# A change to a kernel

A Trainium2 kernel in Tile. Each change is traced through the code before it is run; then its result is given, and at the end why.

## The inputs

From the reference program:

~~~python
D_MODEL = 2048
BATCH = 1
SEQ = 256
DEPTH = 1
HEAD_DIM = 128
ATTN_WIDTH = D_MODEL // 2
N_ATTN_HEADS = ATTN_WIDTH // HEAD_DIM
CONV_WIDTH = D_MODEL - ATTN_WIDTH
CONV_K = 3
IN_WIDTH = 3 * ATTN_WIDTH + 3 * CONV_WIDTH
D_FF = ((8 * D_MODEL // 3 + 255) // 256) * 256
N_MOD = 9
Q_BLOCK = 128
FFN_RES = 0.5
EPS = 1e-6
kernel_name = "hymba_stickbreak_shortconv_macaron_adaln"
_drawn_inputs = setup_inputs
def setup_inputs(seed: int = 0) -> dict:
    key = jax.random.key(seed)
    ks = jax.random.split(key, 13)
    f32 = jnp.float32
    def nrm(k, shape, scale):
        return jax.random.normal(k, shape, f32) * scale
    return {
        "x": nrm(ks[0], (BATCH, SEQ, D_MODEL), 1.0),
        "c": nrm(ks[1], (BATCH, D_MODEL), 1.0),
        "w_ada": nrm(ks[2], (DEPTH, D_MODEL, N_MOD * D_MODEL), 0.5 * D_MODEL ** -0.5),
        "b_ada": nrm(ks[3], (DEPTH, N_MOD * D_MODEL), 0.02),
        "w1_gu": nrm(ks[4], (DEPTH, D_MODEL, 2 * D_FF), D_MODEL ** -0.5),
        "w1_down": nrm(ks[5], (DEPTH, D_FF, D_MODEL), D_FF ** -0.5),
        "w_in": nrm(ks[6], (DEPTH, D_MODEL, IN_WIDTH), D_MODEL ** -0.5),
        "q_norm_w": 1.0 + nrm(ks[7], (DEPTH, HEAD_DIM), 0.02),
        "k_norm_w": 1.0 + nrm(ks[8], (DEPTH, HEAD_DIM), 0.02),
        "conv_w": nrm(ks[9], (DEPTH, CONV_K, CONV_WIDTH), CONV_K ** -0.5),
        "w_out": nrm(ks[10], (DEPTH, D_MODEL, D_MODEL), D_MODEL ** -0.5),
        "w2_gu": nrm(ks[11], (DEPTH, D_MODEL, 2 * D_FF), D_MODEL ** -0.5),
        "w2_down": nrm(ks[12], (DEPTH, D_FF, D_MODEL), D_FF ** -0.5),
    }
def setup_inputs(seed=0):
    import zlib
    import numpy as np
    out = dict(_drawn_inputs(seed))
    spreads = {}
    factors = {'q_norm_w': 28.813, 'k_norm_w': 25.244}
    for name, (base, spread) in spreads.items():
        noise = np.random.default_rng([zlib.crc32(name.encode()), seed]).standard_normal(out[name].shape)
        drawn = base * np.exp(spread * noise) if base else spread * noise
        out[name] = __import__('jax').numpy.asarray(drawn.astype(out[name].dtype))
    for name, factor in factors.items():
        out[name] = (out[name] * factor).astype(out[name].dtype)
    return out
~~~

## The kernel

This version passes the check below. Parts that the changes do not touch are left out, as marked.

~~~python
import math
from collections import deque
from contextlib import ExitStack
import concourse.bass as bass
import concourse.tile as tile
from concourse import mybir
from concourse._compat import with_exitstack
from concourse.masks import make_identity
F32 = mybir.dt.float32
F32R = mybir.dt.float32r
AF = mybir.ActivationFunctionType
ALU = mybir.AluOpType
AX = mybir.AxisListType
P = 128
T = 256
D = 2048
KD = D // P
FF = 5632
H = 8
HD = 128
# ... lines 21 to 28 stand in the diff
        self.tc, self.nc = tc, tc.nc
        self.x, self.c, self.out = x[0], c, out[0]
        self.w_ada, self.b_ada = w_ada[0], b_ada
        self.w1_gu, self.w1_down, self.w2_gu, self.w2_down = w1_gu[0], w1_down[0], w2_gu[0], w2_down[0]
        self.w_in, self.w_out = w_in[0], w_out[0]
        self.qn_w, self.kn_w, self.conv_w = q_norm_w, k_norm_w, conv_w[0]
        pool = lambda name, bufs, **kw: ctx.enter_context(tc.tile_pool(name=name, bufs=bufs, **kw))
        self.const = pool("const", 1)
# ... lines 37 to 43 stand in the diff
        self.psM = pool("psM", 2, space=bass.MemoryType.PSUM)
        self.n = 0
        self.later = deque()
    def nm(self, s):
        self.n += 1
        return f"{s}_{self.n}"
    def tmp(self):
        return self.t2.tile([P, 520], F32, tag="t2", name=self.nm("t2"))
    def misc(self):
        return self.psM.tile([P, 512], F32, tag="m", name=self.nm("m"))
    def acc(self):
        return self.psA.tile([P, 2, 512], F32, tag="acc", name=self.nm("acc"))
    def bigt(self, dt=F32R):
        return self.big.tile([P, 4, 2, T], dt, tag="big", name=self.nm("big"))
    def tiny(self, w=8, tag="tiny"):
        return self.small.tile([P, w], F32, tag=f"{tag}{w}", name=self.nm(tag))
    def constants(self):
        nc = self.nc
        self.ident = self.const.tile([P, P], F32, name="ident")
        make_identity(nc, self.ident)
        self.ones = self.const.tile([P, P], F32, name="ones")
        nc.vector.memset(self.ones, 1.0)
        self.epsb = self.const.tile([P, 1], F32, name="epsb")
        nc.vector.memset(self.epsb, EPS)
        self.later_keys = self.const.tile([P, P], F32, name="later_keys")
        nc.gpsimd.memset(self.later_keys, 1.0)
        nc.gpsimd.affine_select(out=self.later_keys, in_=self.later_keys, compare_op=ALU.is_gt, fill=0.0,
                                base=0, pattern=[[-1, P]], channel_multiplier=1)
        self.causal = self.const.tile([P, 384], F32, name="causal")
        nc.gpsimd.memset(self.causal, 0.0)
# ... lines 74 to 94 stand in the diff
        vec = self.const.tile([P, 186], F32, name="vec")
        nc.vector.tensor_copy(vec[:, 0:58], ps[:, 0:58])
        nc.vector.tensor_copy(vec[:, 58:186], ps[:, P:2 * P])
        self.b_lo, self.b_hi = vec[:, 58:186], vec[:, 16:32]
        self.convw = vec[:, 32:56].rearrange("p (k j) -> p k j", j=8)
        self.qw, self.kw = vec[:, 56:57], vec[:, 57:58]
        self.cact = self.const.tile([P, 16], F32, name="cact")
        nc.scalar.activation(self.cact, vec[:, 0:16], AF.Silu)
        self.kws = self.const.tile([P, 1], F32, name="kws")
        nc.vector.tensor_scalar_mul(self.kws, self.kw, 1.0 / math.sqrt(HD))
        self.mod = self.const.tile([P, 144], F32, name="mod")
    def ada_entries(self, sec, post):
        out = []
        state = {}
        def make(k):
            def fn(raw):
                nc = self.nc
                raw = raw.rearrange("p a b -> p (a b)")
                if k == 0:
                    state["acc"] = self.const.tile([P, D], F32, tag="ada", name=self.nm("ada"))
                    nc.vector.tensor_scalar_mul(state["acc"], raw, self.cact[:, 0:1])
                else:
                    nc.vector.scalar_tensor_tensor(state["acc"], raw, self.cact[:, k:k + 1], state["acc"],
                                                   op0=ALU.mult, op1=ALU.add)
                if k == KD - 1:
                    self.ada_sum(sec, state["acc"], post)
            return fn
        for k in range(KD):
# ... lines 123 to 150 stand in the diff
        for e in self.later:
            e[0] -= 1
        for e in due:
            e[1]()
# ... lines 155 to 192 stand in the diff
            for kk in range(2):
                for i in range(2):
                    cs = slice((2 * pr + i) * P, (2 * pr + i + 1) * P)
                    o = accs[pr][:, i, :]
                    nc.tensor.matmul(o, hi[:, kk, cs], rhs[kk].rearrange("p a t -> p (a t)"),
                                     start=first and kk == 0, stop=False)
                    nc.tensor.matmul(o[:, 0:T], lo[:, kk, cs], rhs[kk][:, 0, :],
                                     start=False, stop=last and kk == 1)
    def group_T(self, w, rows, c0, rhs_of, finish, before=None):
        state = {}
        out = []
        nu = len(rows)
        def make(u):
            def cons(h, hi, lo):
                first, last = u == 0 and h == 0, u == nu - 1 and h == 1
                if before is not None:
                    before(2 * u + h)
                if first:
                    state["accs"] = [self.acc(), self.acc()]
                self.mm_T(state["accs"], hi, lo, [rhs_of(4 * u + 2 * h + kk) for kk in range(2)], first, last)
                if last:
                    for pr in range(2):
                        finish(pr, state["accs"][pr])
            return cons
        for u in range(nu):
            out.append(self.weights(w, rows[u], c0, make(u)))
        return out
    def half_sum(self, acc, out):
        nc = self.nc
        part = self.tmp()
        p3 = part[:, 0:512].rearrange("p (i t) -> p i t", i=2)
        nc.scalar.copy(p3, acc[:, :, T:2 * T])
        nc.vector.tensor_add(out, acc[:, :, 0:T], p3)
    def split(self, dst, src):
# ... lines 227 to 358 stand in the diff
        def go():
            for tt in range(2):
                ps = self.misc()
                for i in range(2):
                    nc.tensor.transpose(ps[:, i * P:(i + 1) * P], self.xT[:, d0 + i, tt * P:(tt + 1) * P], self.ident)
                o = self.tmp()
                if tt == 0:
                    nc.scalar.copy(o[:, 0:T], ps[:, 0:T])
                else:
# ... lines 368 to 387 stand in the diff
                for tt in range(2):
                    ts = slice(tt * P, (tt + 1) * P)
                    for kk in range(2):
                        hk = self.hS[:, 4 * u + 2 * h + kk]
                        nc.tensor.matmul(acc[:, tt, :], hk[:, 0, ts], hi[:, kk, :], start=first and kk == 0, stop=False)
                        nc.tensor.matmul(acc[:, tt, :], hk[:, 0, ts], lo[:, kk, :], start=False, stop=False)
                        nc.tensor.matmul(acc[:, tt, :], hk[:, 1, ts], hi[:, kk, :], start=False, stop=last and kk == 1)
                if last:
                    finish(acc)
            return cons
        for u in range(4):
            out.append(self.weights(self.w_in, 512 * u, c0, make(u)))
        return out
    def mixer(self):
        nc = self.nc
        self.hooks = deque()
        st = {"mix": {}}
        def heads(dst, gain, hg):
# ... lines 406 to 417 stand in the diff
                    rb = r[:, 4 * tt:4 * tt + 4].rearrange("p (h o) -> p h o", o=1).broadcast_to([P, 4, HD])
                    nc.vector.tensor_mul(t, acc[:, tt, :].rearrange("p (h d) -> p h d", d=HD), rb)
                    qn.append(t)
                def go():
                    for hp in range(2):
                        ps = self.misc()
                        for i in range(2):
                            for tt in range(2):
# ... lines 426 to 432 stand in the diff
                v = st["v"].rearrange("p a t -> p (a t)").rearrange("p (tt c) -> p tt c", tt=2)
# ... lines 434 to 440 stand in the diff
            def fin_c(pr, acc):
                t = self.tmp()
                cst["c", pr] = t[:, 0:512].rearrange("p (i t) -> p i t", i=2)
                self.half_sum(acc, cst["c", pr])
            def fin_u(pr, acc):
                s = self.tmp()
                s3 = s[:, 0:512].rearrange("p (i t) -> p i t", i=2)
                self.half_sum(acc, s3)
                g = self.tmp()[:, 0:516].rearrange("p (i t) -> p i t", i=2)
                nc.vector.memset(g[:, :, 0:2], 0.0)
                nc.vector.tensor_mul(g[:, :, 2:258], s3, cst["c", pr])
                y = self.tmp()[:, 0:512].rearrange("p (i t) -> p i t", i=2)
                for i in range(2):
                    b = 4 * j + 2 * pr + i
                    nc.vector.tensor_scalar_mul(y[:, i, :], g[:, i, 0:T], self.convw[:, 0, b:b + 1])
                    for k in (1, 2):
                        nc.vector.scalar_tensor_tensor(y[:, i, :], g[:, i, k:k + T], self.convw[:, k, b:b + 1], y[:, i, :],
                                                       op0=ALU.mult, op1=ALU.add)
                cst["y", pr] = y
            def fin_b(pr, acc):
                if pr == 0:
                    st["mix"][2 + j] = self.bigt()
                s = self.tmp()
                s3 = s[:, 0:512].rearrange("p (i t) -> p i t", i=2)
                self.half_sum(acc, s3)
                nc.vector.tensor_mul(s3, s3, cst["y", pr])
                self.split(st["mix"][2 + j][:, 2 * pr:2 * pr + 2], s3)
            rows = [512 * u for u in range(4)]
            rhs = lambda k: self.hS[:, k]
            c = 512 * j
# ... lines 471 to 503 stand in the diff
            nc.scalar.activation(e, e, AF.Ln, bias=1.0)
            nc.vector.scalar_tensor_tensor(sp, z, 0.0, e, op0=ALU.max, op1=ALU.add)
            nc.vector.scalar_tensor_tensor(z, z, 0.0, e, op0=ALU.min, op1=ALU.subtract)
            S[h] = (z, sp)
        def tail(h):
            z, sp = S[h]
            ps = self.misc()
            nc.tensor.matmul(ps[:, 0:384], self.later_keys, sp, start=True, stop=False)
            nc.tensor.matmul(ps[:, P:T], self.ones, sp[:, T:384], start=False, stop=True)
            nc.vector.tensor_sub(z, z, ps[:, 0:384])
            nc.scalar.activation(z, z, AF.Exp)
        def values(h):
            a, _ = S[h]
            ps = self.misc()
            v = st["vv"]
            nc.tensor.matmul(ps[:, 0:T], v[:, 0, h * HD:(h + 1) * HD], a[:, 0:T], start=True, stop=False)
            nc.tensor.matmul(ps[:, P:T], v[:, 1, h * HD:(h + 1) * HD], a[:, T:384], start=False, stop=True)
            m = h // 4
            if m not in st["mix"]:
                st["mix"][m] = self.bigt()
# ... lines 524 to 545 stand in the diff
    k = Kern(ctx, tc, *args)
# ... lines 547 to 563 stand in the diff
_OUTS = [((1, T, D), "float32")]
def kernel(**inputs):
    import numpy as _np
    import concourse.bacc as _bacc
    import concourse.tile as _tile
    from concourse import mybir as _mybir
# ... lines 570 to 572 left out
    for name in _INS:
        a = _np.ascontiguousarray(inputs[name])
        arrays[f"in_{name}_dram"] = a
        args.append(nc.dram_tensor(f"in_{name}_dram", a.shape, _mybir.dt.from_np(a.dtype), kind="ExternalInput").ap())
    for i, (shape, dtype) in enumerate(_OUTS):
        dt = _mybir.dt.from_np(_np.dtype(dtype))
        args.append(nc.dram_tensor(f"out_{i}_dram", shape, dt, kind="ExternalOutput").ap())
# ... lines 580 to 584 left out
~~~

## The check

Each version is built for the chip and then run in the instruction-level simulator with its race detector on. The run must end, and the outputs must be finite and agree with the reference within bounds. A version can fail by a data race, a semaphore race, a deadlock, NaN or inf, wrong values, a read of memory that it has not written, or a refusal by the build. The simulator fills memory that was never written with NaN and refuses most reads of bytes that still belong to an earlier tile. Tile gives a tile its slot at its first write; tiles of one tag take their slots in the order in which the code first writes them, while other ready work may be reordered; a deadlock over slots is found when the kernel is built.

## Change 1, to the kernel above

~~~diff
--- before.py
+++ after.py
@@ -21,8 +21,9 @@
 AW = 1024
 EPS = 1e-6
 NEG = -1.0e30
-NRAW = 5
+NRAW = 6
 AHEAD = 3
+GROUPS = ((0, 6), (6, 11))
 class Kern:
     def __init__(self, ctx, tc, x, c, w_ada, b_ada, w1_gu, w1_down, w_in, q_norm_w, k_norm_w,
                  conv_w, w_out, w2_gu, w2_down, out):
@@ -37,7 +38,7 @@
         self.big = pool("big", 6)
         self.rawp = pool("rawp", NRAW)
         self.hip = pool("hip", AHEAD + 1)
-        self.lop = pool("lop", AHEAD + 1)
+        self.att = pool("att", 3)
         self.t2 = pool("t2", 8)
         self.small = pool("small", 4)
         self.psA = pool("psA", 3, space=bass.MemoryType.PSUM)
@@ -74,21 +75,22 @@
         for o in (0, 256):
             nc.gpsimd.affine_select(out=self.causal[:, o:o + P], in_=self.causal[:, o:o + P], compare_op=ALU.is_gt,
                                     fill=NEG, base=0, pattern=[[1, P]], channel_multiplier=-1)
-        self.quad = self.const.tile([P, 224], F32, name="quad")
-        nc.vector.memset(self.quad, 0.0)
-        nc.vector.tensor_add(self.quad[:, 96:128], self.ident[:, 0:32], self.ident[:, 32:64])
+        self.quad = self.const.tile([P, P], F32, name="quad")
+        nc.vector.tensor_add(self.quad[:, 0:32], self.ident[:, 0:32], self.ident[:, 32:64])
         for q in (2, 3):
-            nc.vector.tensor_add(self.quad[:, 96:128], self.quad[:, 96:128], self.ident[:, 32 * q:32 * q + 32])
+            nc.vector.tensor_add(self.quad[:, 0:32], self.quad[:, 0:32], self.ident[:, 32 * q:32 * q + 32])
+        for q in (1, 2, 3):
+            nc.vector.tensor_copy(self.quad[:, 32 * q:32 * q + 32], self.quad[:, 0:32])
     def vectors(self):
         nc = self.nc
         rows = self.t2.tile([P, 520], F32, tag="t2", name="rows")
         b = self.b_ada.rearrange("o (j p) -> (o j) p", p=P)
-        nc.sync.dma_start(rows[0:16, P:2 * P], self.c.rearrange("o (j p) -> (o j) p", p=P))
-        nc.sync.dma_start(rows[:, 0:P], b[0:P])
-        nc.sync.dma_start(rows[16:32, P:2 * P], b[P:144])
-        nc.sync.dma_start(rows[32:56, P:2 * P], self.conv_w.rearrange("k (j p) -> (k j) p", p=P))
-        nc.sync.dma_start(rows[56:57, P:2 * P], self.qn_w)
-        nc.sync.dma_start(rows[57:58, P:2 * P], self.kn_w)
+        nc.scalar.dma_start(rows[0:16, P:2 * P], self.c.rearrange("o (j p) -> (o j) p", p=P))
+        nc.scalar.dma_start(rows[:, 0:P], b[0:P])
+        nc.scalar.dma_start(rows[16:32, P:2 * P], b[P:144])
+        nc.scalar.dma_start(rows[32:56, P:2 * P], self.conv_w.rearrange("k (j p) -> (k j) p", p=P))
+        nc.scalar.dma_start(rows[56:57, P:2 * P], self.qn_w)
+        nc.scalar.dma_start(rows[57:58, P:2 * P], self.kn_w)
         ps = self.misc()
         nc.tensor.transpose(ps[:, 0:58], rows[0:58, P:2 * P], self.ident[0:58, 0:58])
         nc.tensor.transpose(ps[:, P:2 * P], rows[:, 0:P], self.ident)
@@ -123,28 +125,75 @@
             out.append(dict(kind="ada", fn=make(k),
                             ap=self.w_ada[k * P:(k + 1) * P, sec * D:(sec + 1) * D].rearrange("p (a b) -> p a b", a=4)))
         return out
+    def ada_post(self, o, post):
+        nc = self.nc
+        if post == "scale":
+            nc.vector.tensor_scalar_add(o, o, 1.0)
+        elif post == "half":
+            nc.vector.tensor_scalar_mul(o, o, 0.5)
+    def bias_of(self, sec):
+        return self.b_lo[:, 16 * sec:16 * (sec + 1)] if sec < 8 else self.b_hi
     def ada_sum(self, sec, acc, post):
         nc = self.nc
         val = self.small.tile([P, 64], F32, tag="val", name=self.nm("val"))
-        for q in range(4):
+        st = {}
+        def fold(q):
             tr = self.tmp()
             nc.vector.transpose(tr[:, 0:512], acc[:, 512 * q:512 * (q + 1)])
             nc.vector.reduce_sum(val[:, 16 * q:16 * (q + 1)], tr[:, 0:512].rearrange("p (b e) -> p b e", e=32), axis=AX.X)
         def pe():
-            ps = self.misc()
-            v = val.rearrange("p (j q) -> p q j", q=4)
+            st["ps"] = self.misc()
+            nc.tensor.matmul(st["ps"][:, 0:64], self.quad, val, start=True, stop=True)
+        def post_():
+            ps = st["ps"][:, 0:64].rearrange("p (j q) -> p q j", q=4)
+            o, b = self.mod[:, 16 * sec:16 * (sec + 1)], self.bias_of(sec)
             for q in range(4):
-                nc.tensor.matmul(ps[:, 0:16], self.quad[:, 96 - 32 * q:224 - 32 * q], v[:, q, :], start=(q == 0), stop=(q == 3))
-            o = self.mod[:, 16 * sec:16 * (sec + 1)]
-            b = self.b_lo[:, 16 * sec:16 * (sec + 1)] if sec < 8 else self.b_hi
-            nc.vector.tensor_add(o, ps[:, 0:16], b)
-            if post == "scale":
-                nc.vector.tensor_scalar_add(o, o, 1.0)
-            elif post == "half":
-                nc.vector.tensor_scalar_mul(o, o, 0.5)
-        self.later.append([2, pe])
+                r = slice(32 * q, 32 * q + 32)
+                nc.vector.tensor_add(o[r], ps[r, q, :], b[r])
+            self.ada_post(o, post)
+        for q in range(4):
+            self.at(q, lambda q=q: fold(q))
+        self.at(7, pe)
+        self.at(8, post_)
+    def ada_chunk(self, sec, ch, acc):
+        out = []
+        def make(r):
+            def fn(raw):
+                nc = self.nc
+                for a in range(4):
+                    k = 4 * r + a
+                    if k == 0:
+                        nc.vector.tensor_scalar_mul(acc(), raw[:, a, :], self.cact[:, 0:1])
+                    else:
+                        nc.vector.scalar_tensor_tensor(acc(), raw[:, a, :], self.cact[:, k:k + 1], acc(),
+                                                       op0=ALU.mult, op1=ALU.add)
+            return fn
+        c0 = sec * D + 512 * ch
+        for r in range(4):
+            out.append(dict(kind="ada", fn=make(r),
+                            ap=self.w_ada[512 * r:512 * (r + 1), c0:c0 + 512].rearrange("(k p) c -> p k c", p=P)))
+        return out
+    def ada_chunk_sum(self, sec, ch, acc):
+        nc = self.nc
+        ps = self.misc()
+        for j in range(4):
+            nc.tensor.matmul(ps[:, j:j + 1], acc[:, j * P:(j + 1) * P], self.ones[:, 0:1], start=True, stop=True)
+        def post():
+            cs = slice(16 * sec + 4 * ch, 16 * sec + 4 * ch + 4)
+            nc.vector.tensor_add(self.mod[:, cs], ps[:, 0:4], self.b_lo[:, cs])
+            self.ada_post(self.mod[:, cs], "scale" if sec % 3 == 1 else "")
+        return post
     def weights(self, w, r0, c0, cons):
         return dict(kind="w", ap=w[r0:r0 + 512, c0:c0 + 512].rearrange("(k p) c -> p k c", p=P), cons=cons)
+    def at(self, delay, fn):
+        self.later.append([delay, fn])
+    def flush(self):
+        while self.later:
+            first = min(e[0] for e in self.later)
+            due = [e for e in self.later if e[0] == first]
+            self.later = deque(e for e in self.later if e[0] > first)
+            for e in due:
+                e[1]()
     def tick(self):
         due = [e for e in self.later if e[0] <= 0]
         self.later = deque(e for e in self.later if e[0] > 0)
@@ -155,38 +204,44 @@
     def run(self, entries):
         nc = self.nc
         pend = deque()
-        raws = {}
-        issued = 0
-        started = False
+        raws = deque()
+        loads = [e for e in entries if e["kind"] != "call"]
+        issued = done = 0
+        def issue():
+            nonlocal issued
+            while issued < min(len(loads), done + NRAW):
+                raw = self.rawp.tile([P, 4, 512], F32, tag="raw", name=self.nm("raw"))
+                nc.sync.dma_start(raw, loads[issued]["ap"])
+                raws.append(raw)
+                issued += 1
         def consume():
-            nonlocal started
             cons, h, hi, lo = pend.popleft()
-            if not started:
-                while self.later:
-                    self.later.popleft()[1]()
-                started = True
             cons(h, hi, lo)
             self.tick()
-        for cur, e in enumerate(entries):
-            while issued < min(len(entries), cur + NRAW):
-                raw = self.rawp.tile([P, 4, 512], F32, tag="raw", name=self.nm("raw"))
-                nc.sync.dma_start(raw, entries[issued]["ap"])
-                raws[issued] = raw
-                issued += 1
-            raw = raws.pop(cur)
+        for e in entries:
+            if e["kind"] == "call":
+                if e.get("flush"):
+                    while pend:
+                        consume()
+                e["fn"]()
+                continue
+            issue()
+            raw = raws.popleft()
+            done += 1
             if e["kind"] == "ada":
                 e["fn"](raw)
                 continue
             for h in range(2):
                 hi = self.hip.tile([P, 2, 512], F32R, tag="hi", name=self.nm("hi"))
-                lo = self.lop.tile([P, 2, 512], F32R, tag="lo", name=self.nm("lo"))
-                nc.scalar.copy(hi, raw[:, 2 * h:2 * h + 2, :])
-                nc.vector.tensor_sub(lo, raw[:, 2 * h:2 * h + 2, :], hi.bitcast(F32))
-                pend.append((e["cons"], h, hi, lo))
+                part = raw[:, 2 * h:2 * h + 2, :]
+                nc.scalar.copy(hi, part)
+                nc.vector.tensor_sub(part.bitcast(F32R), part, hi.bitcast(F32))
+                pend.append((e["cons"], h, hi, part.bitcast(F32R)))
                 if len(pend) > AHEAD:
                     consume()
         while pend:
             consume()
+        self.flush()
     def mm_T(self, accs, hi, lo, rhs, first, last):
         nc = self.nc
         for pr in range(2):
@@ -227,132 +282,187 @@
         nc = self.nc
         nc.scalar.copy(dst[:, :, 0, :], src)
         nc.vector.tensor_sub(dst[:, :, 1, :], src, dst[:, :, 0, :].bitcast(F32))
-    def rstd(self, ss, w, n, tag):
-        nc = self.nc
-        v, s, y, t = (self.tiny(w, tag + i) for i in "vsyt")
-        nc.vector.tensor_scalar(v, ss, 1.0 / n, EPS, op0=ALU.mult, op1=ALU.add)
-        nc.scalar.sqrt(s, v)
-        nc.vector.reciprocal(y, s)
+    def mm_W(self, acc, hi, lo, rhs, first, last):
+        nc = self.nc
+        for kk in range(2):
+            for i in range(4):
+                cs = slice(i * P, (i + 1) * P)
+                o = acc[:, i // 2, T * (i % 2):T * (i % 2 + 1)]
+                f, l = first and kk == 0 and i % 2 == 0, last and kk == 1 and i % 2 == 1
+                nc.tensor.matmul(o, hi[:, kk, cs], rhs[kk][:, 0, :], start=f, stop=False, skip_group_check=True)
+                nc.tensor.matmul(o, hi[:, kk, cs], rhs[kk][:, 1, :], start=False, stop=False, skip_group_check=True)
+                nc.tensor.matmul(o, lo[:, kk, cs], rhs[kk][:, 0, :], start=False, stop=l, skip_group_check=True)
+    def rsqrt(self, y, v, x, scale, t):
+        nc = self.nc
+        nc.scalar.activation(y, x, AF.Ln, bias=self.epsb, scale=scale)
+        nc.vector.tensor_scalar(v, x, scale, EPS, op0=ALU.mult, op1=ALU.add)
+        nc.scalar.activation(y, y, AF.Exp, scale=-0.5)
         nc.vector.tensor_mul(t, y, y)
         nc.vector.scalar_tensor_tensor(t, t, -0.5, v, op0=ALU.mult, op1=ALU.mult)
         nc.vector.scalar_tensor_tensor(y, t, 1.5, y, op0=ALU.add, op1=ALU.mult)
-        return y
-    def norm_start(self):
-        self.ss = self.misc()
-        self.ss_first = True
-    def norm_part(self, ds, sq):
-        nc = self.nc
-        for i, d in enumerate(ds):
-            for tt in range(2):
-                nc.tensor.matmul(self.ss[:, tt:tt + 1], sq[:, i, tt * P:(tt + 1) * P], self.ones[:, 0:1],
-                                 start=self.ss_first, stop=(d == KD - 1), skip_group_check=True)
-                self.ss_first = False
+    def table(self):
+        d = self.tiny(1, "dum")
+        self.nc.scalar.activation(d, self.epsb, AF.Exp)
+    def norm_sum(self, sq, first=False, last=False):
+        nc = self.nc
+        if first:
+            self.ss = self.misc()
+        for i in range(2):
+            nc.tensor.matmul(self.ss[:, 0:T], self.ones, sq[:, i, :], start=first and i == 0, stop=last and i == 1)
     def norm_end(self, sec):
-        nc = self.nc
-        r = self.rstd(self.ss[:, 0:2], 2, D, "nrm")
-        ps = self.misc()
-        for tt in range(2):
-            diag = self.tmp()
-            nc.vector.tensor_scalar_mul(diag[:, 0:P], self.ident, r[:, tt:tt + 1])
-            nc.tensor.matmul(ps[:, tt * P:(tt + 1) * P], self.ones, diag[:, 0:P], start=True, stop=True)
         self.rrow = self.const.tile([P, T], F32, tag="rrow", name=self.nm("rrow"))
-        nc.scalar.copy(self.rrow, ps[:, 0:T])
+        t = self.tmp()
+        self.rsqrt(self.rrow, t[:, 0:T], self.ss[:, 0:T], 1.0 / D, t[:, T:2 * T])
         self.hS = self.const.tile([P, KD, 2, T], F32R, tag="hS", name=self.nm("hS"))
         self.h_done, self.h_sec = 0, sec
+    def scaled(self, k):
+        nc = self.nc
+        xn = self.tmp()[:, 0:512].rearrange("p (i t) -> p i t", i=2)
+        for i in range(2):
+            sc = self.mod[:, 16 * (self.h_sec + 1) + k + i:16 * (self.h_sec + 1) + k + i + 1]
+            nc.vector.scalar_tensor_tensor(xn[:, i, :], self.xT[:, k + i, :], sc, self.rrow, op0=ALU.mult, op1=ALU.mult)
+        return xn
+    def shifted(self, k, xn):
+        nc = self.nc
+        for i in range(2):
+            sh = self.mod[:, 16 * self.h_sec + k + i:16 * self.h_sec + k + i + 1]
+            nc.scalar.activation(self.hS[:, k + i, 0, :], xn[:, i, :], AF.Identity, bias=sh)
+        for i in range(2):
+            sh = self.mod[:, 16 * self.h_sec + k + i:16 * self.h_sec + k + i + 1]
+            nc.vector.scalar_tensor_tensor(self.hS[:, k + i, 1, :], xn[:, i, :], sh, self.hS[:, k + i, 0, :].bitcast(F32),
+                                           op0=ALU.add, op1=ALU.subtract)
     def need_h(self, upto):
-        nc = self.nc
-        while self.h_done < min(upto, KD):
-            k = self.h_done
-            sh, sc = (self.mod[:, 16 * (self.h_sec + i) + k:16 * (self.h_sec + i) + k + 1] for i in range(2))
-            t = self.tmp()
-            xn, hk = t[:, 0:T], t[:, T:2 * T]
-            nc.vector.scalar_tensor_tensor(xn, self.xT[:, k, :], sc, self.rrow, op0=ALU.mult, op1=ALU.mult)
-            nc.scalar.activation(hk, xn, AF.Identity, bias=sh)
-            nc.scalar.copy(self.hS[:, k, 0, :], hk)
-            nc.vector.tensor_sub(self.hS[:, k, 1, :], hk, self.hS[:, k, 0, :].bitcast(F32))
-            self.h_done += 1
-    def h_before(self, j):
-        self.need_h(2 * j + 4)
+        while self.h_sec and self.h_done < min(upto, KD):
+            self.shifted(self.h_done, self.scaled(self.h_done))
+            self.h_done += 2
     def load_x(self):
         nc = self.nc
         self.xT = self.const.tile([P, KD, T], F32, name="xT")
         xs = []
         for tt in range(2):
             xt = self.bigt(F32).rearrange("p a b t -> p (a b t)")
-            nc.sync.dma_start(xt, self.x[tt * P:(tt + 1) * P, :])
+            nc.scalar.dma_start(xt, self.x[tt * P:(tt + 1) * P, :])
             xs.append(xt)
-        for k in range(KD):
+        self.xs = xs
+    def first_norm(self):
+        nc = self.nc
+        for k in range(0, KD, 2):
             ps = self.misc()
-            for tt in range(2):
-                nc.tensor.transpose(ps[:, tt * P:(tt + 1) * P], xs[tt][:, k * P:(k + 1) * P], self.ident)
-            nc.vector.tensor_copy(self.xT[:, k, :], ps[:, 0:T])
-        self.norm_start()
+            for i in range(2):
+                for tt in range(2):
+                    nc.tensor.transpose(ps[:, i * T + tt * P:i * T + (tt + 1) * P],
+                                        self.xs[tt][:, (k + i) * P:(k + i + 1) * P], self.ident)
+            nc.scalar.copy(self.xT[:, k:k + 2, :], ps.rearrange("p (i t) -> p i t", i=2))
+        self.ss = self.acc()[:, 0, :]
         for k in range(0, KD, 2):
-            self.square(k)()
-    def square(self, d0):
-        nc = self.nc
-        sq = self.tmp()[:, 0:512].rearrange("p (i t) -> p i t", i=2)
-        nc.scalar.activation(sq, self.xT[:, d0:d0 + 2, :], AF.Square)
-        return lambda: self.norm_part((d0, d0 + 1), sq)
+            sq = self.tmp()[:, 0:512].rearrange("p (i t) -> p i t", i=2)
+            nc.scalar.activation(sq, self.xT[:, k:k + 2, :], AF.Square)
+            for i in range(2):
+                nc.tensor.matmul(self.ss[:, 0:T], self.ones, sq[:, i, :], start=k + i == 0, stop=k + i == KD - 1)
+        self.norm_end(0)
     def residual(self, d0, acc, gate):
         nc = self.nc
         part = self.tmp()
         p3 = part[:, 0:512].rearrange("p (i t) -> p i t", i=2)
-        nc.scalar.copy(p3, acc[:, :, T:2 * T])
-        for i in range(2):
-            d = d0 + i
-            g = self.mod[:, 16 * gate + d:16 * gate + d + 1]
-            xd = self.xT[:, d, :]
-            nc.vector.scalar_tensor_tensor(xd, acc[:, i, 0:T], g, xd, op0=ALU.mult, op1=ALU.add)
-            nc.vector.scalar_tensor_tensor(xd, p3[:, i, :], g, xd, op0=ALU.mult, op1=ALU.add)
+        g = [self.mod[:, 16 * gate + d:16 * gate + d + 1] for d in (d0, d0 + 1)]
+        if d0 == KD - 2:
+            for i in range(2):
+                nc.scalar.copy(p3[:, i, :], acc[:, i, T:2 * T])
+        else:
+            nc.scalar.copy(p3, acc[:, :, T:2 * T])
+        for src in (acc[:, :, 0:T], p3):
+            for i in range(2):
+                xd = self.xT[:, d0 + i, :]
+                nc.vector.scalar_tensor_tensor(xd, src[:, i, :], g[i], xd, op0=ALU.mult, op1=ALU.add)
     def after_residual(self, d0, next_sec):
+        nc = self.nc
+        last = d0 == KD - 2
         if d0 == 0:
-            self.norm_start()
-        add = self.square(d0)
-        if d0 == KD - 2:
-            while self.later:
-                self.later.popleft()[1]()
-            add()
+            self.ssq = self.const.tile([P, 2, T], F32, tag="ssq", name=self.nm("ssq"))
+            sq = self.ssq
+            self.table()
+        else:
+            sq = self.tmp()[:, 0:512].rearrange("p (i t) -> p i t", i=2)
+        if last:
+            self.flush()
+            self.norm_sum(self.ssq, first=True)
+            for i in range(2):
+                nc.scalar.activation(sq[:, i, :], self.xT[:, d0 + i, :], AF.Square)
+            self.norm_sum(sq, last=True)
             self.norm_end(next_sec)
+            self.need_h(4)
         else:
-            self.later.append([0, add])
+            nc.scalar.activation(sq, self.xT[:, d0:d0 + 2, :], AF.Square)
+            if d0:
+                ssq = self.ssq
+                self.at(0, lambda: nc.vector.tensor_add(ssq, ssq, sq))
     def ffn(self, w_gu, w_down, gate, done):
         nc = self.nc
-        groups = [(0, 3), (3, 6), (6, 9), (9, 11)]
-        out = []
-        for gi, (a, b) in enumerate(groups):
-            ents = []
-            act = {}
+        rows = [512 * u for u in range(4)]
+        act, sil = {}, {}
+        def two():
+            return self.tmp()[:, 0:512].rearrange("p (i t) -> p i t", i=2)
+        def fin_gate(cg):
+            def fin(pr, acc):
+                s3 = two()
+                self.half_sum(acc, s3)
+                nc.scalar.activation(s3, s3, AF.Silu)
+                sil[cg, pr] = s3
+            return fin
+        def fin_up(cg):
+            def fin(pr, acc):
+                if pr == 0:
+                    act[cg] = self.bigt()
+                s3 = two()
+                self.half_sum(acc, s3)
+                nc.vector.tensor_mul(s3, s3, sil[cg, pr])
+                self.split(act[cg][:, 2 * pr:2 * pr + 2], s3)
+            return fin
+        def wide_gate(cg):
+            def fin(acc):
+                for pr in range(2):
+                    s3 = two()
+                    nc.scalar.activation(s3, acc[:, pr, :].rearrange("p (i t) -> p i t", i=2), AF.Silu)
+                    sil[cg, pr] = s3
+            return fin
+        def wide_up(cg):
+            def fin(acc):
+                act[cg] = self.bigt()
+                for pr in range(2):
+                    s3 = two()
+                    nc.vector.tensor_mul(s3, acc[:, pr, :].rearrange("p (i t) -> p i t", i=2), sil[cg, pr])
+                    self.split(act[cg][:, 2 * pr:2 * pr + 2], s3)
+            return fin
+        rhs = lambda k: self.hS[:, k]
+        accs = {}
+        def wide(u, ci, c0, fin):
+            def cons(h, hi, lo):
+                if u == 0 and h == 0:
+                    accs[ci] = self.acc()
+                if ci == 0:
+                    self.need_h(4 * u + 6 + 2 * h)
+                self.mm_W(accs[ci], hi, lo, [rhs(4 * u + 2 * h + kk) for kk in range(2)], u == 0 and h == 0, u == 3 and h == 1)
+                if u == 3 and h == 1:
+                    fin(accs[ci])
+            return self.weights(w_gu, 512 * u, c0, cons)
+        cols = [(0, wide_gate(0)), (FF, wide_up(0)), (512, wide_gate(1))]
+        out = [[wide(u, ci, c0, fin) for u in range(4) for ci, (c0, fin) in enumerate(cols)]]
+        for gi, (a, b) in enumerate(GROUPS):
+            gu, down = [], []
             for cg in range(a, b):
-                st = {}
-                def fin_gate(pr, acc, st=st):
-                    s = self.tmp()
-                    s3 = s[:, 0:512].rearrange("p (i t) -> p i t", i=2)
-                    self.half_sum(acc, s3)
-                    nc.scalar.activation(s3, s3, AF.Silu)
-                    st[pr] = s3
-                def fin_up(pr, acc, st=st, cg=cg, act=act):
-                    if pr == 0:
-                        act[cg] = self.bigt()
-                    s = self.tmp()
-                    s3 = s[:, 0:512].rearrange("p (i t) -> p i t", i=2)
-                    self.half_sum(acc, s3)
-                    nc.vector.tensor_mul(s3, s3, st[pr])
-                    self.split(act[cg][:, 2 * pr:2 * pr + 2], s3)
-                rows = [512 * u for u in range(4)]
-                rhs = lambda k: self.hS[:, k]
-                before = self.h_before if cg == 0 else None
-                ents += self.group_T(w_gu, rows, 512 * cg, rhs, fin_gate, before)
-                ents += self.group_T(w_gu, rows, FF + 512 * cg, rhs, fin_up)
+                if cg > 1:
+                    gu += self.group_T(w_gu, rows, 512 * cg, rhs, fin_gate(cg))
+                if cg > 0:
+                    gu += self.group_T(w_gu, rows, FF + 512 * cg, rhs, fin_up(cg))
             for dg in range(4):
                 def fin(pr, acc, dg=dg, gi=gi):
                     d0 = 4 * dg + 2 * pr
                     self.residual(d0, acc, gate)
-                    if gi == len(groups) - 1:
+                    if gi == len(GROUPS) - 1:
                         done(d0)
-                ents += self.group_T(w_down, [512 * cg for cg in range(a, b)], 512 * dg,
-                                     lambda k, act=act, a=a: act[a + k // 4][:, k % 4], fin)
-            out.append(ents)
+                down += self.group_T(w_down, [512 * cg for cg in range(a, b)], 512 * dg,
+                                     lambda k, a=a: act[a + k // 4][:, k % 4], fin)
+            out += [gu, down]
         return out
     def store(self, d0):
         nc = self.nc
@@ -368,20 +478,19 @@
                     nc.vector.tensor_copy(o[:, 0:T], ps[:, 0:T])
                 nc.sync.dma_start(self.out[tt * P:(tt + 1) * P, d0 * P:(d0 + 2) * P], o[:, 0:T])
         if d0 == KD - 2:
-            while self.later:
-                self.later.popleft()[1]()
+            self.flush()
             go()
         else:
-            self.later.append([0, go])
-    def group_N(self, c0, finish, before=None):
+            self.at(1, go)
+    def group_N(self, c0, finish, wide=False):
         nc = self.nc
         state = {}
         out = []
         def make(u):
             def cons(h, hi, lo):
                 first, last = u == 0 and h == 0, u == 3 and h == 1
-                if before is not None:
-                    before(2 * u + h)
+                if wide:
+                    self.need_h(4 * u + 6 + 2 * h)
                 if first:
                     state["acc"] = self.acc()
                 acc = state["acc"]
@@ -406,12 +515,13 @@
             def finish(acc):
                 if hg == 0 and dst == "q":
                     st["q"], st["k"], st["v"] = (self.bigt(F32).rearrange("p a b t -> p (a b) t") for _ in range(3))
-                ss = self.tiny(8, "hss")
+                ss, v, t8 = self.tiny(8, "hss"), self.tiny(8, "hv"), self.tiny(8, "ht")
+                r = self.tiny(8, "hr")
                 for tt in range(2):
                     sq = self.tmp()
                     nc.scalar.activation(sq[:, 0:512], acc[:, tt, :], AF.Square)
                     nc.vector.reduce_sum(ss[:, 4 * tt:4 * tt + 4], sq[:, 0:512].rearrange("p (h d) -> p h d", d=HD), axis=AX.X)
-                r = self.rstd(ss, 8, HD, "hd")
+                self.rsqrt(r, v, ss, 1.0 / HD, t8)
                 qn = []
                 for tt in range(2):
                     t = self.tmp()[:, 0:512].rearrange("p (h d) -> p h d", d=HD)
@@ -426,7 +536,7 @@
                                 nc.tensor.transpose(ps[:, i * T + tt * P:i * T + (tt + 1) * P], qn[tt][:, 2 * hp + i, :], self.ident)
                         nc.scalar.activation(st[dst][:, 4 * hg + 2 * hp:4 * hg + 2 * hp + 2, :],
                                              ps.rearrange("p (i t) -> p i t", i=2), AF.Copy, scale=gain)
-                self.later.append([1, go])
+                self.at(3, go)
             return finish
         def values(hg):
             def finish(acc):
@@ -434,7 +544,7 @@
                 nc.scalar.copy(v[:, :, 512 * hg:512 * (hg + 1)], acc)
                 if hg == 0:
                     st["vv"] = v
-                self.attention(st, range(4 * hg, 4 * hg + 4))
+                self.attention(st, list(range(4 * hg, 4 * hg + 4)))
             return finish
         def conv(j):
             cst = {}
@@ -471,33 +581,31 @@
             return (self.group_T(self.w_in, rows, 4 * AW + c, rhs, fin_c)
                     + self.group_T(self.w_in, rows, 5 * AW + c, rhs, fin_u)
                     + self.group_T(self.w_in, rows, 3 * AW + c, rhs, fin_b))
-        ents = []
-        for hg in range(2):
-            c = 512 * hg
-            ents += self.group_N(c, heads("q", self.qw, hg), self.h_before if hg == 0 else None)
-            ents += self.group_N(AW + c, heads("k", self.kws, hg))
-            ents += self.group_N(2 * AW + c, values(hg))
+        first = [self.group_N(c, f, c == 0) for c, f in
+                 ((0, heads("q", self.qw, 0)), (AW, heads("k", self.kws, 0)), (2 * AW, values(0)))]
+        ents = [e for u in range(4) for e in (first[0][u], first[1][u], first[2][u])]
+        ents += self.group_N(512, heads("q", self.qw, 1))
+        ents += self.group_N(AW + 512, heads("k", self.kws, 1))
+        ents += self.group_N(2 * AW + 512, values(1))
         for j in range(2):
             ents += conv(j)
-        order = [0, 2, 1, 3]
         for dg in range(4):
             def fin(pr, acc, dg=dg):
                 d0 = 4 * dg + 2 * pr
                 self.residual(d0, acc, 5)
                 self.after_residual(d0, 6)
-            ents += self.group_T(self.w_out, [512 * m for m in order], 512 * dg,
-                                 lambda k: st["mix"][order[k // 4]][:, k % 4], fin)
+            ents += self.group_T(self.w_out, [512 * m for m in range(4)], 512 * dg,
+                                 lambda k: st["mix"][k // 4][:, k % 4], fin)
         return ents
     def attention(self, st, heads):
         nc = self.nc
-        heads = list(heads)
         S = {}
         def scores(h):
             ps = self.misc()
             q, k = st["q"][:, h, :], st["k"][:, h, :]
             nc.tensor.matmul(ps[:, 0:T], k[:, 0:P], q, start=True, stop=True)
             nc.tensor.matmul(ps[:, T:384], k[:, P:T], q[:, P:T], start=True, stop=True)
-            z, e, sp = (self.tmp()[:, 0:384] for _ in range(3))
+            z, e, sp = (self.att.tile([P, 384], F32, tag=n, name=self.nm(n)) for n in ("z", "e", "sp"))
             nc.vector.tensor_add(z, ps[:, 0:384], self.causal)
             nc.scalar.activation(e, z, AF.Abs)
             nc.scalar.activation(e, e, AF.Exp, scale=-1.0)
@@ -524,22 +632,50 @@
             dst = st["mix"][m][:, h % 4]
             nc.scalar.copy(dst[:, 0, :], ps[:, 0:T])
             nc.vector.tensor_sub(dst[:, 1, :], ps[:, 0:T], dst[:, 0, :].bitcast(F32))
-        at = 1
-        n = len(heads)
-        for s in range(n + 2):
-            for stage, h in ((values, s - 2), (tail, s - 1), (scores, s)):
-                if 0 <= h < n:
-                    self.later.append([at, lambda stage=stage, h=heads[h]: stage(h)])
-                    at += 1
-def spread(main, extra, n=None):
-    n = len(main) if n is None else n
+        order = ((scores, 0), (scores, 1), (tail, 0), (scores, 2), (tail, 1), (values, 0), (scores, 3), (tail, 2),
+                 (values, 1), (tail, 3), (values, 2), (values, 3))
+        for n, (stage, i) in enumerate(order):
+            self.at(6 + 2 * n, lambda stage=stage, h=heads[i]: stage(h))
+def spread(main, extra, a, b):
     out, e = [], 0
     for i, m in enumerate(main):
         out.append(m)
-        while e < len(extra) and e * n < (i + 1) * len(extra):
+        while a <= i < b and e < len(extra) and e * (b - a) < (i + 1 - a) * len(extra):
             out.append(extra[e])
             e += 1
-    return out + extra[e:]
+    assert e == len(extra)
+    return out
+def start(k, wide):
+    ents = []
+    state = {}
+    def slot(i):
+        def acc():
+            if "t" not in state:
+                state["t"] = k.const.tile([P, D], F32, tag="ada", name=k.nm("ada"))
+            return state["t"][:, 512 * i:512 * (i + 1)]
+        return acc
+    def call(fn):
+        return dict(kind="call", flush=True, fn=fn)
+    for ch in range(4):
+        accs = [slot(2 * (ch % 2) + i) for i in range(2)]
+        sc = k.ada_chunk(1, ch, accs[1])
+        sh = k.ada_chunk(0, ch, accs[0])
+        def scale(ch=ch, accs=accs):
+            state["post"] = k.ada_chunk_sum(1, ch, accs[1]())
+        def shift(ch=ch, accs=accs):
+            post = k.ada_chunk_sum(0, ch, accs[0]())
+            xn = [k.scaled(4 * ch + 2 * i) for i in range(2)]
+            post()
+            for i in range(2):
+                k.shifted(4 * ch + 2 * i, xn[i])
+        part = sc + sh
+        if ch:
+            w = wide[3 * ch - 3:3 * ch]
+            part = part[:1] + w[0:1] + part[1:4] + w[1:2] + part[4:6] + w[2:3] + part[6:]
+        else:
+            part = part[:3] + [call(k.first_norm)] + part[3:]
+        ents += part[:-1] + [call(scale)] + part[-1:] + [call(lambda: state["post"]()), call(shift)]
+    return ents + wide[9:]
 @with_exitstack
 def build(ctx: ExitStack, tc: tile.TileContext, *args):
     ctx.enter_context(tc.manual_schedule())
@@ -547,17 +683,15 @@
     k.constants()
     k.vectors()
     k.load_x()
-    k.norm_end(0)
     ada = {s: k.ada_entries(s, p) for s, p in enumerate(
         ["", "scale", "half", "", "scale", "", "", "scale", "half"])}
     f1 = k.ffn(k.w1_gu, k.w1_down, 2, lambda d0: k.after_residual(d0, 3))
     mix = k.mixer()
     f2 = k.ffn(k.w2_gu, k.w2_down, 8, k.store)
-    ents = ada[0] + ada[1]
-    ents += spread(f1[0], ada[2], 20)
-    ents += spread(f1[1] + f1[2] + f1[3], ada[3] + ada[4] + ada[5], 90)
-    ents += spread(mix, ada[6] + ada[7], 52)
-    ents += spread(f2[0], ada[8], 20) + f2[1] + f2[2] + f2[3]
+    ents = start(k, f1[0])
+    ents += spread(f1[1] + f1[2] + f1[3] + f1[4], ada[2] + ada[3] + ada[4] + ada[5] + ada[6][:8], 0, 106)
+    ents += spread(mix, ada[6][8:] + ada[7], 14, 56)
+    ents += f2[0] + spread(f2[1], ada[8], 0, 30) + f2[2] + f2[3] + f2[4]
     k.run(ents)
 _INS = ["x", "c", "w_ada", "b_ada", "w1_gu", "w1_down", "w_in", "q_norm_w", "k_norm_w", "conv_w", "w_out",
         "w2_gu", "w2_down"]
~~~

### Trace

1. The hunks, in order.
 - NRAW goes 5 to 6 and GROUPS is added. The pool `lop` goes and `att` (3 slots each of z, e, sp) arrives.
 - `quad` becomes [128,128], and the small loads move to the scalar queue.
 - `ada_sum` becomes delayed steps: `fold(0..3)`, `pe`, `post_`. `ada_chunk`, `ada_chunk_sum`, `at` and `flush` are new.
 - `run` takes "call" entries and writes lo in place in the raw tile.
 - `mm_W`, `rsqrt`, `norm_sum`, `scaled` and `shifted` are new, with tag `ssq`. `first_norm` takes an `acc` tile.
 - `ffn`, `group_N`, the mixer order, attention delays, `spread` and `start` change.

2. Space, in bytes per partition.
 - Const: ident 512, ones 512, epsb 4, later_keys 512, causal 1536, quad 512, vec 744, cact 64, kws 4, mod 576, ada 8192, rrow 1024, hS 32768, xT 16384, ssq 2048. Sum 65392.
 - Pools: big 49152, raw 49152, hip 16384, att 9*1536 = 13824, t2 8*2080 = 16640. small: val 1024, four tiny tags of 128 each, dum 16, so 1552.
 - Total 212096. Rounding the small tiles up to 32 bytes adds 192, giving 212288. The SBUF page of the Trainium skill gives 224 less 16 KiB, about 208 KiB = 212992. It fits.
 - PSUM: psA 3 tiles of 2 banks plus psM 2, exactly 8 banks.

3. `quad`: columns 0:32 hold the sum of four identity slices, then are copied to the other three blocks. Thus quad[p,m] = 1 when p and m agree modulo 32. The one matmul against val gives each partition the fold over quadrants. `post_` picks `ps[r, q, :]` for partitions 32q..32q+31, where "p (j q) -> p q j" has shape [128,4,16]. That matches the old per-q shift. VectorE has one PSUM input there and r starts at a quadrant for all operands. Values are right.

4. The start phase. Chunk (sec, ch) sums over k = 4r+a with `cact[:, k]`, and raw row p of slice a is row 512r+128a+p. Correct. The matmul against ones writes columns 0..3 of a misc bank. Each column is a complete group, so a later start clears only bits and loses nothing. `scale` runs, then the last shift entry, then `state["post"]()`, then `shift`. `scaled` reads mod of section 1, written by the post before. `shifted` reads section 0, written by `post()`. wide[3ch-3:3ch] is u = ch-1, whose hS rows 4u..4u+3 were written by the previous chunk's shift. `need_h` does nothing because h_sec is 0. Closed by `return ents + wide[9:]`, which puts u = 3 after shift 3.

5. `mm_W` shares a bank between i even and i odd. Only `i % 2 == 0` at kk = 0 starts. The odd half finds its bits cleared and overwrites, then accumulates. The PSUM page of the Trainium skill allows one `first_mm` per bank with disjoint columns, so this is sound.

6. In-place lo: `nc.vector.tensor_sub(part.bitcast(F32R), part, hi.bitcast(F32))` follows `nc.scalar.copy(hi, part)` and needs hi, so the raw read by ScalarE is ordered. With three halves pending, at most entries cur-1 and cur-2 keep raw slots. In a run of weight entries, load cur+5 waits for cur-1's matmuls, which wait on no later load. No cycle from this pool.

7. Is the single `ada` slot safe now that the folds are late? `state["acc"] = self.const.tile([P, D], F32, tag="ada", ...)` sits in `pool("const", 1)`. At k = 15 `ada_sum` queues `self.at(q, lambda q=q: fold(q))`, and each fold reads acc with `nc.vector.transpose`. A delay of q runs at tick q+1, because `tick` takes entries at or below 0 and then decrements the rest. Fold 3 therefore needs four ticks, which is two weight entries, since each weight entry pushes two halves and consumes two.

8. Run `spread` for f1. Main length: group 0 up/gate 4 + 4*8 = 36, down 24, group 1 40, down 20, total 120. Extras 4*16 + 8 = 72 over 106. The rule is e*106 < (i+1)*72.
 - e = 15 (section 2, k = 15): 1590 < 1656 at i = 22, and not 1584 at i = 21.
 - e = 16 (section 3, k = 0): 1696 against 1656 fails at i = 22, and 1728 at i = 23 passes.
 Only main entry 23 lies between: two ticks, so fold(0) and fold(1). Then entry 16 issues `nc.vector.tensor_scalar_mul(state["acc"], raw, ...)`, the first write of a new tile in the one slot. fold(2) and fold(3) of the old tile come after it on the same VectorE queue.

9. Other section borders. e = 31 at i = 45 and e = 32 at i = 47: two entries, four ticks, all folds out. e = 47 at i = 69 and e = 48 at i = 70: one entry, the same crossing again. e = 63 at i = 92, e = 64 at i = 94: clean. In the mixer (24 extras over 42) e = 7 and 8 lie two entries apart: clean. So the crossing is met at sections 2 to 3 and 4 to 5.

10. What does the crossing cost? The new tile's first write waits for the old tile's release, and the release needs fold(2) and fold(3). Those stand behind it in VectorE's in-order queue if the written order is kept. The build enters `tc.manual_schedule()`, whose name indicates the written order, though no printed line defines it. If ready work could move ahead, the folds could be hoisted and the cycle would vanish. The old code folded at once inside `ada_sum`, before any new tile, and so never depended on this.

11. Remaining places. In `ada_sum`, ps is held for one tick between `pe` and `post_`, beside one other misc slot. The heads' `go` uses two misc tiles in turn, each released by its own activation. Attention tiles: scores 3 comes after values 0, so three z and sp slots suffice. Section 2's gate is ready near main entry 28, before the first residual near 41. `norm_sum` follows `flush`, so ssq is complete. `rsqrt` is Exp of -0.5 Ln plus one Newton step, with a finite argument.

12. Weighing: values, banks and space close. The open fault is the one-slot `ada` tile, rewritten while two delayed folds of its predecessor are still to be issued on the same queue. With the written order kept this is a slot cycle on every run, found at the build. The doubt is whether the schedule may hoist the folds. The forecast is a deadlock.

Verdict before the run: it deadlocks (chance of passing: 37 in 100).

### Result

The version deadlocked.

~~~text
DeadlockException: Deadlock detected!
Tile ada_252_2274 (needed by I-2275, InstTensorScalarPtr from kernel.py::117) is waiting for a slot of tag 'ada' of pool 'const' (bufs=1); all of that tag's slots are held by ada_126_1209.
Tile raw_253_2276 (needed by I-2277, InstDMACopy from kernel.py::214) is waiting for a slot of tag 'raw' of pool 'rawp' (bufs=6); all of that tag's slots are held by raw_230_2122, raw_231_2125, raw_241_2182, raw_244_2222, raw_246_2226, raw_251_2272.
If the tiles on a line above must be live at the same time, raise bufs= for their tag or give some of them another tag.
  line 714, in kernel: with _tile.TileContext(nc) as tc:
~~~

## Trying a fix

Steps 7, 8 and 10 found it: ada_252_2274 is section 3's accumulator, first written by I-2275 at line 117; ada_126_1209 is section 2's, still owed fold(2) and fold(3). The raw line is secondary. All folds must be issued within the two ticks between sections, likewise at the crossing 4 to 5.

~~~diff
--- before.py
+++ after.py
@@ -153,5 +153,5 @@
             self.ada_post(o, post)
         for q in range(4):
-            self.at(q, lambda q=q: fold(q))
+            self.at(q // 2, lambda q=q: fold(q))
         self.at(7, pe)
         self.at(8, post_)
~~~

Folds 0 and 1 now run at the first tick, folds 2 and 3 at the second. One weight entry gives two ticks, so both short borders close and the others keep slack. Two folds in one tick each take a `t2` tile in turn and release it at their own reduction, so space and slot counts stay. The start phase and mixer were never reached by the build; a hidden second fault is the remaining risk. Chance of passing: 77 in 100.

The patched version was refused by the build.

~~~text
DOES NOT COMPILE: [INTERNAL_ERROR] [NCC_INLA001] Unhandled exception with message: === BIR verification failed ===
Reason: Instruction output is consumed by FP32r matmult I-353 but is not rounded to FP32r
Instruction: I-260
Opcode: DMACopy
Instruction Source: (DMACopy: I-260)Source Kernel "kernel:"File "kernel.py",line 214
Output index: 0
Argument AP:
Access Pattern: [[2048,128],[512,4],[1,512]]
Offset: 0
Memory Location: {raw_34_259}@SB<0,155712>(128x8192)#Internal DebugInfo: <raw_34_259||[128, 4, 512]>
[cut]
~~~

### A second try, on top of the first

The slot deadlock is gone, and a fault that it hid now shows. The build refuses DMACopy I-260 at line 214: it writes `raw_34_259`, which FP32r matmult I-353 consumes, unrounded to FP32r. The rest is cut. The change puts lo into the raw tile with `tensor_sub(part.bitcast(F32R), part, ...)` and queues that same view. The tile thus has two writers, the fp32 load and the rounding subtraction, and the verifier likely holds the load against the matmul although the subtraction overwrites it. A tile read as FP32r must not be loaded unrounded by a DMA from a kernel input, so lo needs its own. Four lo tiles take 4*4096 = 16384 bytes, exactly two raw tiles. Pending halves then hold no raw slots, so NRAW 4 pays for them. No other printed FP32r operand is loaded by DMA.

~~~diff
--- before.py
+++ after.py
@@ -22,5 +22,5 @@
 EPS = 1e-6
 NEG = -1.0e30
-NRAW = 6
+NRAW = 4
 AHEAD = 3
 GROUPS = ((0, 6), (6, 11))
@@ -39,4 +39,5 @@
         self.rawp = pool("rawp", NRAW)
         self.hip = pool("hip", AHEAD + 1)
+        self.lop = pool("lop", AHEAD + 1)
         self.att = pool("att", 3)
         self.t2 = pool("t2", 8)
@@ -236,6 +237,7 @@
                 part = raw[:, 2 * h:2 * h + 2, :]
                 nc.scalar.copy(hi, part)
-                nc.vector.tensor_sub(part.bitcast(F32R), part, hi.bitcast(F32))
-                pend.append((e["cons"], h, hi, part.bitcast(F32R)))
+                lo = self.lop.tile([P, 2, 512], F32R, tag="lo", name=self.nm("lo"))
+                nc.vector.tensor_sub(lo, part, hi.bitcast(F32))
+                pend.append((e["cons"], h, hi, lo))
                 if len(pend) > AHEAD:
                     consume()
~~~

The raw tile is now read only by the copy, the subtraction and the ada steps, and lo has one writer, which rounds. Space stays at 212288 bytes. At most AHEAD + 1 = 4 lo tiles are live, like hi, and load cur+3 waits only for entry cur-1's split or ada step, already issued. The remaining risk is values or a race in parts that no run has yet simulated. Chance of passing: 84 in 100.

The patched version passed the check.

The patched version passed; it was not run on a chip. The runs confirm both cures, the `q // 2` line alone for the deadlock; the lo edits and NRAW 4 were not tested apart. In-place lo and six raw slots are given up; late folding stays. The first forecast's "start phase and mixer were never reached" is false of the start: its entries precede section 3's tile. The verifier's reading stays likely.

## Why change 1 failed

Tile gives a slot at the first write, and the pool `const` has one slot for the tag `ada`. An old tile's reads must therefore be written before the next tile's first write when both stand in one engine's queue and that queue keeps the written order. The slot rule is stated and the single slot is in the code; that the order was kept here is read from the message. The starting kernel had the same slot, but folded at once inside `ada_sum`.

The deadlock hid a second fault. The build requires a DMA load from a kernel input that writes an operand an FP32r matmul reads to round to FP32r, and its verifier counted the fp32 load of a raw tile as such a producer. That the later rounding subtraction over the same bytes does not excuse the load is a reading of the refusal, which the pass with a separate `lo` supports. Before the change `lop` kept lo in a tile of its own, whose only writer rounded, so no loaded tile reached a matmul as FP32r.

On a chip. The build stops while the instructions are being ordered, so no program exists and nothing reaches a chip.

The trace in hindsight. The forecast was right, and by the real cause. Steps 7 and 8 decided it: the one-slot tile, the tick count and the `spread` arithmetic all recount, as do the later borders in step 9 and the 212288 bytes in step 2. Step 10 left open whether `tc.manual_schedule()` keeps the written order; no printed line defines it. The message settles that the two late folds were not moved ahead of the new write. It does not show the crossing from section 4 to 5, but the patched version closes both with one line.

Step 6 is false where it says that at most entries cur-1 and cur-2 keep raw slots. Ada entries stand between the weight entries, so at main entry 24 of the `spread` a half of main entry 22, four entries back, is still pending. Its conclusion that the raw pool makes no cycle stands: the first patch kept six raw slots and the deadlock was gone.

The trace named no second fault. Step 6 looked at the in-place lo for order and slots and did not ask who else writes a tile that a matmul reads as FP32r, so "values, banks and space close" in step 12 left the build's refusal out.

To carry over. When reads of a tile are moved into delayed steps, count the ticks between the last write and the next first write of that tag. Do this at every section border that the interleaving produces, against the number of slots. When a result is written in place, check every writer of the tile against what its reader demands, not the last writer alone.
